# A change to a kernel

A Trainium2 kernel in raw Bass. Each change is traced through the code before it is run; then its result is given, and at the end why.

## The inputs

From the reference program:

~~~python
D_MODEL = 1024
BATCH = 1
SEQ = 256
DEPTH = 2
HEAD_DIM = 64
HEADS_PER_GROUP = 8
DILATION_GROUPS = ((128, 1), (512, 4), (2048, 16))
N_GROUPS = len(DILATION_GROUPS)
ATTN_WIDTH = N_GROUPS * HEADS_PER_GROUP * HEAD_DIM
ATTN_OUT_WIDTH = HEADS_PER_GROUP * HEAD_DIM
CONV_CH = D_MODEL
CONV_WIDTH = 31
D_FF = ((8 * D_MODEL // 3 + 255) // 256) * 256
IN_WIDTH = 3 * ATTN_WIDTH + 2 * CONV_CH + 2 * D_MODEL
ROPE_THETA = 10000.0
Q_BLOCK = 128
EPS = 1e-6
NEG = -1e30
RNN_WIDTH = 1024
RNN_BLOCKS = 16
RNN_CONV = 4
LRU_C = 8.0
NSA_HEADS = 16
NSA_KV_HEADS = 4
GQA_REP = NSA_HEADS // NSA_KV_HEADS
CMP_BLOCK = 32
CMP_STRIDE = 16
CMP_HIDDEN = 128
SLC_BLOCK = 64
SLC_TOPK = 4
WINDOW = 256
Q_CHUNK = 64
FORCE_BONUS = 1.0e4
ROPE_THETA_2 = 500000.0
ROPE_DIM = HEAD_DIM // 4
SC_WIDTH = D_MODEL
SC_CONV = 3
D_FF_2 = 2816
FFN_CONV = 3
NEG_2 = -1e30
AB_SPLITS = (RNN_WIDTH, RNN_WIDTH, NSA_HEADS * HEAD_DIM) + (NSA_KV_HEADS * HEAD_DIM,) * 6 + (3 * NSA_HEADS,)
def setup_inputs(seed=0):
    out = dict(first_inputs(seed))
    for name, value in second_inputs(seed + 1).items():
        if name != "x":
            out[name + "_2"] = value
    return out
def setup_inputs(seed=0):
    import zlib
    import numpy as np
    out = dict(_drawn_inputs(seed))
    spreads = {}
    factors = {'ffn1_norm': 2.679,
     'mix_norm': 3.199,
     'q_norm': 8.0,
     'k_norm': 8.0,
     'conv_ln_g': 2.694,
     'ffn2_norm': 3.201,
     'norm_ffn_post_2': 3.105,
     'lru_b_r_2': 8.0,
     'lru_b_i_2': 8.0,
     'cmp_pe_k_2': 45.493,
     'cmp_pe_v_2': 8.0,
     'sc_conv_b_2': 6.031,
     'ffn_conv_b_2': 3.492}
    for name, (base, spread) in spreads.items():
        noise = np.random.default_rng([zlib.crc32(name.encode()), seed]).standard_normal(out[name].shape)
        drawn = base * np.exp(spread * noise) if base else spread * noise
        out[name] = __import__('jax').numpy.asarray(drawn.astype(out[name].dtype))
    for name, factor in factors.items():
        out[name] = (out[name] * factor).astype(out[name].dtype)
    return out
~~~

## The kernel

This version passes the check below. Parts that the changes do not touch are left out, as marked.

~~~python
import math
from contextlib import ExitStack
import numpy as np
import concourse.bass as bass
from concourse import mybir
ALU = mybir.AluOpType
ACT = mybir.ActivationFunctionType
F32 = mybir.dt.float32
F32R = mybir.dt.float32r
X_AXIS = mybir.AxisListType.X
P = 128
D_MODEL = 1024
SEQ = 256
DEPTH = 2
KT = D_MODEL // P
TT = SEQ // P
D_FF = 2816
FT = D_FF // P
HD = 64
# ... lines 20 to 22 left out
QT = GROUPS * GT
# ... lines 24 to 27 left out
NSA_HEADS = 16
NSA_KV = 4
# ... lines 30 to 45 left out
class Count:
    def __init__(self):
        self.count, self.now, self.per, self.before = {}, None, {}, {}
    def next(self, sem, k=1):
        self.count[sem.name] = n = self.count.get(sem.name, 0) + k
        return n if self.now is None else self.now * self.per[sem.name] + n
# ... lines 52 to 57 left out
        self.before = {name: self.count.get(name, 0) for name in self.per}
    def turned(self, number):
# ... lines 60 to 64 left out
def vector_columns():
# ... lines 66 to 74 left out
            n += width
    for name, width in (("c", KT), ("rnn_conv_w", KT * RNN_TAPS), ("rnn_conv_b", KT), ("b_r", KT), ("b_i", KT),
                        ("lam", KT), ("sc_conv_w", KT * SHORT_TAPS), ("sc_conv_b", KT), ("pe_k", CMP_BLOCK // 2),
                        ("pe_v", CMP_BLOCK // 2), ("wk2", P), ("wv2", HD)):
        at[name, 0] = n
        n += width
# ... lines 81 to 88 stand in the diff
                      ("cmp0", N_CMP), ("cmp1", N_CMP), ("seen0", 1), ("seen1", 1),
# ... lines 90 to 96 stand in the diff
    t = {}
    eye = np.eye(P, dtype=np.float64)
    t["identity"] = eye
    t["mean_all"] = np.full((P, P), 1.0 / D_MODEL)
    head = np.kron(np.eye(P // HD), np.ones((HD, HD)))
    t["mean_head"] = head / HD
    def rotation(half):
        r = np.zeros((HD, HD))
        for d in range(half):
            r[d + half, d] = -1.0
            r[d, d + half] = 1.0
        return r
    rot, rot16 = rotation(HD // 2), rotation(HD // 8)
    t["rot"] = np.kron(np.eye(2), rot)
    t["rot16"] = np.kron(np.eye(2), rot16)
    for par in range(2):
# ... lines 113 to 115 left out
        t[f"rotdup{par}"] = np.kron(pick, np.concatenate([rot16] * 2, 1))
# ... lines 117 to 122 left out
    half = HD // 8
    inv = np.power(np.float32(500000.0), -np.arange(half, dtype=np.float32) / np.float32(half))
    ang = (pos[:, None] * inv[None, :]).astype(np.float32).astype(np.float64)
    c, s = np.ones((HD, SEQ)), np.zeros((HD, SEQ))
    c[:2 * half] = np.tile(np.cos(ang).T, (2, 1))
    s[:2 * half] = np.tile(np.sin(ang).T, (2, 1))
    t["cos16"], t["sin16"] = np.tile(c, (2, 1)), np.tile(s, (2, 1))
    for q in range(TT):
# ... lines 131 to 144 left out
    t["one"] = np.ones((P, 1))
    t["eps"] = np.full((P, 1), EPS)
    return np.concatenate([t[n] for n in TABLES], 1).astype(np.float32)
def build(nc, x_in, weights, vecs_in, tables_in, bv_in, mod_in, out):
    with ExitStack() as ctx:
        def sb(name, *shape, dt=F32):
            return ctx.enter_context(nc.sbuf_tensor(name, [P, *shape], dt))
        def sem(name):
            return ctx.enter_context(nc.semaphore(name))
        x = sb("x", KT, SEQ)
# ... lines 155 to 160 stand in the diff
        h_hi = sb("h_hi", KT, SEQ, dt=F32R)
        h_lo = sb("h_lo", KT, SEQ, dt=F32R)
        vecs = sb("vecs", N_VEC)
        tabs = sb("tabs", N_TAB)
        gate_a = sb("gate_a", 2, SEQ)
        hid_hi = sb("hid_hi", 2, SEQ, dt=F32R)
        hid_lo = sb("hid_lo", 2, SEQ, dt=F32R)
        fpad = sb("fpad", 2, SHORT_TAPS - 1 + SEQ)
        mod_w = sb("mod_w_buf", MOD_BUF, TILE)
        modv = sb("modv", DEPTH, MOD_PARTS, KT)
        c_act = sb("c_act", KT, P // 4)
        mod_rows = sb("mod_rows", 2 * P)
        decay = sb("decay", KT)
        tiny = sb("tiny", 8, KT)
        nmax = sb("nmax", 2 * TT * NSA_HEADS)
        rsum = sb("rsum", 2 * TT * NSA_HEADS)
        rrec = sb("rrec", 2 * TT * NSA_HEADS)
        ARENA = 20750
        arena = sb("arena", ARENA)
# ... lines 180 to 194 left out
        vt = take(TT, QT * P)
# ... lines 196 to 201 left out
        y_tm = kf[:, 0:GT, :].rearrange("p a b -> p (a b)").rearrange("p (a b) -> p a b", a=TT)
        gmix = qf[:, 0:KT, :]
        q_root = nmax[:, TT * GH:TT * GH + QT * 2 * TT]
# ... lines 205 to 213 left out
        vsw = take(2, TT, NSA_KV * HD)
        glog = take(TT, 3 * NSA_HEADS)
# ... lines 216 to 235 left out
        y2t = it.rearrange("p a b -> p (a b)").rearrange("p (a b) -> p a b", a=TT)
# ... lines 237 to 239 left out
        bank = [ctx.enter_context(nc.psum_tensor(f"bank{i}", [P, 512], F32)) for i in range(8)]
        UP = 4
        def half(b, k):
            return bank[b][:, k * SEQ:(k + 1) * SEQ]
        def two(ap):
            return ap.rearrange("p (a b) -> p a b", a=2)
        def tab(name):
            at, width = TABLES[name]
            return tabs[:, at:at + width]
# ... lines 249 to 251 left out
        def rows(ap, n):
            return ap[:, None, :].broadcast_to([P, n, ap.shape[-1]])
        def cols(ap, n):
            return ap[:, :, None].broadcast_to([P, ap.shape[1], n])
# ... lines 256 to 267 left out
        hi_ready = sem("weight_high_parts_ready")
        lo_ready = [sem(f"weight_low_part_ready{i}") for i in range(SPLIT)]
        w_used = sem("weight_tiles_used")
        pair_full = sem("pair_in_psum")
        pair_free = [sem(f"pair_bank_free{i}") for i in range(2)]
        dve_link = sem("dve_result_written")
        act_link = sem("act_result_written")
# ... lines 275 to 280 stand in the diff
        x_ready = sem("x_tiles_updated")
        y_pair = sem("mixer_output_pair_taken")
        y_down = sem("ffn_output_bank_taken")
        gate_ready = sem("activated_gate_ready")
        gate_copied = sem("gate_tile_copied")
        gate_convolved = sem("gate_tile_convolved")
# ... lines 287 to 363 left out
        units = TT * GH
        LN_MEAN, LN_VAR = 2, 4
        nsa_units = TT * NSA_HEADS
        @block.sync
        def _(sp):
            w = Count()
            sp.dma_start(x[:, :, :], x_in).then_inc(x_loaded, 16)
            sp.dma_start(tabs[:, 0:NORM_TAB], tables_in[:, 0:NORM_TAB]).then_inc(x_loaded, 16)
            sp.dma_start(vecs[:, :], vecs_in).then_inc(vecs_loaded, 16)
            for n in range(RAW):
                sp.dma_start(w_raw[:, n, :], weights[n]).then_inc(w_full[n], 16)
                if n == SPLIT - 1:
                    sp.dma_start(tabs[:, NORM_TAB:], tables_in[:, NORM_TAB:]).then_inc(tabs_loaded, 16)
# ... lines 377 to 395 left out
        def _(pe):
# ... lines 397 to 400 left out
            def mm(o, lhs, rhs, start=True, stop=True, sig=None, share=False):
                ins = pe.matmul(o, lhs, rhs, start=start, stop=stop, skip_group_check=share)
                if sig is not None:
                    ins.then_inc(sig, 1)
                elif state["release"]:
                    ins.then_inc(w_used, 1)
                    state["release"] = False
                return ins
# ... lines 409 to 416 left out
            def product(o, n, k, hi, lo, first, last, sig=None, share=False):
                at = slice(k * P, k * P + P)
                mm(o, w_hi[:, n, at], hi, first, False, share=share)
                mm(o, w_hi[:, n, at], lo, False, False, share=share)
                mm(o, w_lo[:, n, at], hi, False, last, sig, share)
# ... lines 422 to 428 left out
            def column(o, each=None, sig=None, order=range(KT), hi=h_hi, lo=h_lo):
                n = slot()
                for k, kt in enumerate(order):
                    if each is not None:
                        pe.wait_ge(each, w.next(each))
                    product(o, n, kt, hi[:, kt, :], lo[:, kt, :], k == 0, k == KT - 1,
                            sig if k == KT - 1 else None)
                slot_done()
            def column_pair(each=None, frees="pair", order=range(KT)):
# ... lines 438 to 448 stand in the diff
                    pe.wait_ge(hid_ready, w.next(hid_ready))
                    for m in range(KT):
                        product(half(m // 2, m % 2), n, m, hid_hi[:, par, :], hid_lo[:, par, :],
                                j == 0 and m % 2 == 0, last, down_full if last and m % 2 else None, share=True)
                    slot_done()
                column_pair(h_ready, None)
                if mod:
                    mod_tiles(2)
                column_pair(None, None)
                if mod:
                    mod_cols()
# ... lines 460 to 466 left out
                w.turned((FT - 2) // 2)
                state["tile"], state["pair"] = t0 + 3 * (FT - 2), p0 + FT - 2
                down(FT - 1, (FT - 1) % 2, last=True)
            def token_product(o, tok, kt, n, at, first, last, sig=None):
                mm(o, h_hi[:, kt, tok], w_hi[:, n, at], first, False, share=True)
                mm(o, h_lo[:, kt, tok], w_hi[:, n, at], False, False, share=True)
                mm(o, h_hi[:, kt, tok], w_lo[:, n, at], False, last, sig, share=True)
            def token_pair():
                b = pair_bank()
                for c in range(2):
                    n = slot()
                    for tt in range(TT):
                        for k in range(KT // 2):
                            last = c == 1 and k == KT // 2 - 1
                            token_product(bank[b][:, tt * SEQ:(tt + 1) * SEQ], slice(tt * P, (tt + 1) * P),
                                          c * KT // 2 + k, n, slice(k * SEQ, (k + 1) * SEQ),
                                          (c, tt, k) == (0, 0, 0), last, pair_full if last and tt == TT - 1 else None)
                    slot_done()
            def branch_gates():
                b = pair_bank()
                n = slot()
                for tt in range(TT):
                    for kt in range(KT):
                        token_product(bank[b][:, tt * SEQ:tt * SEQ + 3 * NSA_HEADS], slice(tt * P, (tt + 1) * P), kt, n,
                                      slice(kt * P, kt * P + 3 * NSA_HEADS), (tt, kt) == (0, 0), kt == KT - 1,
                                      pair_full if (tt, kt) == (TT - 1, KT - 1) else None)
                slot_done()
            def turn(o, src, sig=None):
                ins = pe.transpose(o, src, tab("identity"))
                if sig is not None:
                    ins.then_inc(sig, 1)
            def first_mixer(l):
                if l == 0:
                    pe.wait_ge(tabs_loaded, w.next(tabs_loaded, 16))
                for m in range(KT):
                    column_pair(h_ready if m == 0 else None)
                    if m == 0:
                        mod_tiles(2)
                    if m == 1:
                        mod_cols()
                def qk_stats(i):
# ... lines 508 to 513 left out
                    if i < QT // 2:
                        for c in range(2):
                            for qt in range(TT):
                                at = (c * TT + qt) * 2
                                mm(bank[6][:, at:at + 2], sq_buf[:, i % 2, c * SEQ + qt * P:c * SEQ + (qt + 1) * P],
                                   tab("mean_head")[:, 0:P:HD], sig=hm_full if (c, qt) == (1, TT - 1) else None)
                    else:
                        mm(bank[6][:, :], tab("mean_head"), sq_buf[:, i % 2, :], sig=hm_full)
                    mm(bank[7][:, :], tab("rot"), z_buf[:, i % 2, :], sig=rot_full)
                for i in range(QT):
# ... lines 524 to 526 left out
                    if i in (QT // 2, QT - 3):
                        mod_tiles(3, 3)
                mod_tiles(2, 3)
                for i in range(QT // 2):
# ... lines 531 to 533 left out
                    if i == 2:
                        mod_cols(3)
# ... lines 536 to 538 left out
                def scores(u):
                    hd, qt = u // TT, u % TT
# ... lines 541 to 543 left out
                    for g in range(GROUPS):
                        k0, k1 = (0, SEQ) if g == 0 else (qt * P, (qt + 1) * P)
                        at = 0 if g == 0 else SEQ + (g - 1) * P
                        mm(bank[u % 2][:, at:at + k1 - k0],
                           qf[p0:p0 + HD, g * GT + hd // 2, qt * P:(qt + 1) * P],
                           kf[p0:p0 + HD, g * GT + hd // 2, k0:k1], sig=sc_full if g == GROUPS - 1 else None)
# ... lines 550 to 554 left out
                def values(u):
                    hd, qt = u // TT, u % TT
                    pe.wait_ge(pt_ready, w.next(pt_ready))
                    for b, (tt, g) in enumerate(((0, 0), (1, 0), (qt, 1), (qt, 2))):
                        mm(bank[6 + qt][:, hd * HD:(hd + 1) * HD], probs_t[:, u % 2, b * P:(b + 1) * P],
                           vt[:, tt, (g * GH + hd) * HD:(g * GH + hd + 1) * HD], b == 0, b == 3,
# ... lines 561 to 569 left out
                for i in range(KT):
                    column_pair()
                    if i == 1:
                        pe.wait_ge(ytm_ready, w.next(ytm_ready))
                        for qt in range(TT):
                            for b in range(GT):
                                turn(bank[2 + qt][:, b * P:(b + 1) * P], y_tm[:, qt, b * P:(b + 1) * P],
                                     yt_full if (qt, b) == (TT - 1, GT - 1) else None)
                    if i == LN_MEAN:
                        pe.wait_ge(conv_ready, w.next(conv_ready))
                        for kt in range(KT):
                            mm(half(6, 0), tab("mean_all"), conv[:, kt, :], kt == 0, kt == KT - 1,
                               cmean_full if kt == KT - 1 else None)
                    if i == LN_VAR:
                        pe.wait_ge(csq_ready, w.next(csq_ready))
                        for kt in range(KT):
                            mm(half(6, 1), tab("mean_all"), work[:, kt, :], kt == 0, kt == KT - 1,
                               cvar_full if kt == KT - 1 else None)
                    if i in (LN_VAR - 1, KT - 3):
                        mod_tiles(3)
                    if i == KT - 1:
                        mod_tiles(2)
                pe.wait_ge(ya_ready, w.next(ya_ready))
                for i in range(KT // 2):
                    b = pair_bank()
                    n = slot()
                    for c in range(2):
                        for kt in range(GT):
                            product(half(b, c), n, c * GT + kt, h_hi[:, kt, :], h_lo[:, kt, :], kt == 0,
                                    kt == GT - 1, pair_full if (c, kt) == (1, GT - 1) else None)
                    slot_done()
                mod_cols()
# ... lines 602 to 606 left out
            def mod_tiles(count, b=7):
                for _ in range(count):
                    n = state["mod"]
                    part, kt = divmod(n, KT)
                    state["mod"] += 1
                    if n == 0:
                        pe.wait_ge(c_ready, w.next(c_ready))
                    if kt == 0 and part:
                        pe.wait_ge(mod_ready, w.next(mod_ready))
                    pe.wait_ge(mod_w_full[n % MOD_BUF], w.next(mod_w_full[n % MOD_BUF], 16))
                    blocks = mod_w[:, n % MOD_BUF, :].rearrange("p (h j c) -> p j h c", h=2, j=4)
                    for j in range(4):
                        rows = slice(j * P // 4, (j + 1) * P // 4)
                        mm(bank[b][rows, 0:2 * P].rearrange("p (h c) -> p h c", h=2), c_act[:, kt, :], blocks[:, j],
                           kt == 0, kt == KT - 1, mod_w_used if j == 3 else None)
                    if kt == KT - 1:
                        pe.wait_ge(mod_w_used, n + 1)
                        pe.sem_inc(mod_row_full, 1)
            def mod_cols(b=7):
                pe.wait_ge(mod_row_taken, w.next(mod_row_taken))
                for h in range(2):
                    mm(bank[b][:, 2 * P + 4 * h:2 * P + 4 * h + 4], mod_rows[:, h * P:(h + 1) * P], tab("pick"),
                       sig=mod_col_full if h else None)
            def recurrent_nsa_mixer():
                column_pair(h_ready)
                mod_tiles(2)
                column_pair()
                mod_cols()
                column_pair()
                column_pair()
                for kind in range(2):
                    for g in range(NSA_KV):
                        mm(half(2 * kind + g // 2, g % 2), tab(f"dup{g % 2}"),
                           zk[:, kind, (g // 2) * SEQ:(g // 2 + 1) * SEQ],
                           sig=kdup_full if g == NSA_KV - 1 else None)
                column_pair()
                column_pair()
                def q_rotated(i):
                    if i >= 2:
                        pe.wait_ge(qrot_free, w.next(qrot_free))
                    mm(bank[6 + i % 2][:, :], tab("rot16"), qn[:, 2 * i:2 * i + 2, :].rearrange("p a b -> p (a b)"),
                       sig=qrot_full)
                def k_rotated(kind):
                    for g in range(NSA_KV):
                        src = zk[:, kind, (g // 2) * SEQ:(g // 2 + 1) * SEQ]
                        mm(half(g // 2, g % 2), tab(f"dup{g % 2}"), src)
                        mm(half(2 + g // 2, g % 2), tab(f"rotdup{g % 2}"), src,
                           sig=kr_full if g == NSA_KV - 1 else None)
# ... lines 655 to 675 left out
                for m in range(KT):
                    b = pair_bank()
                    product(half(b, 0), r_slot, m, h_hi[:, m, :], h_lo[:, m, :], True, True)
                    product(half(b, 1), i_slot, m, h_hi[:, m, :], h_lo[:, m, :], True, True, pair_full)
# ... lines 680 to 682 left out
                for kind in range(2):
                    for t in range(2):
# ... lines 685 to 687 left out
                        for k in range(KT):
# ... lines 689 to 691 left out
                            product(bank[b][:, at:at + (N_CMP + 1) * NSA_KV], n, k,
# ... lines 693 to 695 left out
                                    share=True)
# ... lines 697 to 700 left out
                mm(bank[6][:, 0:NSA_KV * N_CMP], vec("wk2", 0, 0, P), hk)
                pe.wait_ge(hrep_ready, w.next(hrep_ready))
                for g in range(NSA_KV):
                    mm(bank[6][:, HD + g * HD:HD + (g + 1) * HD], hrep[:, g].rearrange("p a b -> p (a b)"),
                       vec("wv2", 0, 0, HD), sig=cmp_full if g == NSA_KV - 1 else None)
# ... lines 706 to 712 left out
                for qt in range(TT):
                    for par in range(2):
                        for k in range(NSA_HEADS // 2):
                            hd = 2 * k + par
                            g, p0 = hd // NSA_REP, HD * par
                            mm(bank[par][:, k * CMP_ROOM:k * CMP_ROOM + N_CMP], q_half(qn, hd, qt),
                               kcmp[p0:p0 + HD, g * N_CMP:(g + 1) * N_CMP],
                               sig=cs_full if (par, k) == (1, NSA_HEADS // 2 - 1) else None)
# ... lines 721 to 728 left out
                    for g in range(NSA_KV):
                        mm(half(6 + g // 2, g % 2), pct[:, g * P:(g + 1) * P],
                           v4[:, g].rearrange("p a b -> p (a b)"), sig=co_full if g == NSA_KV - 1 else None)
                pe.wait_ge(co_free, w.next(co_free))
                def scores(u):
# ... lines 734 to 737 left out
                    for br in range(2):
                        mm(bank[u % 2][:, br * length:(br + 1) * length], q_half(qr, hd, qt),
                           kr[p0:p0 + HD, br, hd // NSA_REP, 0:length], sig=sc_full if br else None)
# ... lines 741 to 746 left out
                def values(u):
# ... lines 748 to 753 left out
                    for br in range(2):
                        for kt in range(qt + 1):
                            at = (r * 2 + br) * HD
                            mm(bank[6 + lot % 2][:, at:at + HD],
# ... lines 758 to 775 left out
                for i in range(KT // 2):
                    column_pair(None, y_pair)
            def short_conv_mixer():
                for m in range(KT):
                    column_pair(h_ready if m == 0 else None)
                for i in range(KT // 2):
                    column_pair(None, vc_sum)
# ... lines 783 to 809 stand in the diff
                mean_squares()
                mean_squares()
                ffn()
                mean_squares()
            assert state["mod"] == DEPTH * MOD_PARTS * KT
            assert state["tile"] == N_TILES, (state["tile"], N_TILES)
        @block.scalar
        def _(act):
# ... lines 818 to 839 left out
                b = UP + state["pair"] % 2
                state["pair"] += 1
                return b, pair_free[b - UP]
            def squares(src, ready):
                for kt in range(KT):
                    if kt % 2 == 0 and ready is not None:
# ... lines 846 to 852 stand in the diff
                    act.wait_ge(scaled, w.next(scaled))
                    act_f(h_hi[:, kt, :], work[:, kt, :], ACT.Identity,
                          bias=shift[:, kt:kt + 1] if shift is not None else 0.0).then_inc(high_ready, 1)
                w.skip(h_ready, KT)
            def split_high(raw, ready):
                for i in range(0, KT, 2):
                    act.wait_ge(ready, w.next(ready))
                    act_f(h_hi[:, i:i + 2, :], raw[:, i:i + 2, :], ACT.Copy).then_inc(high_ready, 1)
            def ffn_steps(step):
# ... lines 862 to 869 left out
                w.turned(FT // 2 - 1)
# ... lines 871 to 875 left out
            def plain_step(par, t):
                act.wait_ge(pair_full, w.next(pair_full))
                act_f(gate_a[:, par, :], half(UP + par, 0), ACT.Silu).then_inc(gate_ready, 1)
            def conv_step(par, t):
                act.wait_ge(pair_full, w.next(pair_full))
                act_f(fpad[:, par, SHORT_TAPS - 1:], half(UP + par, 0), ACT.Copy).then_inc(gate_copied, 1)
# ... lines 882 to 884 left out
            def heads(count, exponentials, turned, n_turned):
                for u in range(count + 1):
# ... lines 887 to 889 left out
                    if u >= 1:
                        act.wait_ge(pt_full, w.next(pt_full))
                        n = n_turned(u - 1)
                        act_f(turned[:, (u - 1) % 2, 0:n], bank[2 + (u - 1) % 2][:, 0:n], ACT.Copy).then_inc(pt_ready, 1)
            def first_mixer(l):
# ... lines 895 to 897 left out
                for m in range(KT):
                    b, _ = next_pair()
                    act_f(gate_a[:, m % 2, :], half(b, 1), ACT.Sigmoid,
                          bias=vec("b_in", l, KT + m)).then_inc(gate_ready, 1)
                    high_parts(state["tile"] + 2)
                def head_root(i):
                    act.wait_ge(hm_full, w.next(hm_full))
                    if i < QT // 2:
                        act_f(q_root[:, 4 * TT * i:4 * TT * (i + 1)], bank[6][:, 0:4 * TT], ACT.Sqrt, bias=tab("eps")
                              ).then_inc(hm_root, 1)
                    else:
                        act_f(root_buf[:, i % 2, :], bank[6][:, :], ACT.Sqrt, bias=tab("eps")).then_inc(hm_root, 1)
                for i in range(QT):
# ... lines 911 to 916 left out
                    for c in range(2):
                        bias = vec("b_in", l, 2 * KT + 2 * i + c)
                        act_f(z_buf[:, i % 2, c * SEQ:(c + 1) * SEQ], half(b, c), ACT.Identity, bias=bias)
                        ins = act_f(sq_buf[:, i % 2, c * SEQ:(c + 1) * SEQ], half(b, c), ACT.Square, bias=bias)
# ... lines 921 to 927 left out
                def exponential(u):
                    act_f(probs[:, u % 2, :], scores_s[:, u % 2, :], ACT.Exp, bias=nmax[:, u:u + 1],
                          accum_out=rsum[:, u:u + 1]).then_inc(p_ready, 1)
                heads(units, exponential, probs_t, lambda u: 4 * P)
                for i in range(KT):
                    b, free = next_pair()
                    for c in range(2):
                        ins = act_f(gates[:, 2 * i + c, :], half(b, c), ACT.Sigmoid,
                                    bias=vec("b_in", l, 2 * KT + 2 * QT + 2 * i + c))
                    ins.then_inc(free, 1)
                    if i == LN_VAR - 1:
                        act.wait_ge(centred, w.next(centred))
                        act_f(work[:, :, :], conv, ACT.Square).then_inc(csq_ready, 1)
                    if i == LN_VAR:
                        act.wait_ge(cvar_full, w.next(cvar_full))
                        act_f(rinv[:, :], half(6, 1), ACT.Sqrt, bias=tab("eps")).then_inc(croot, 1)
                    if i == LN_VAR + 1:
                        act.wait_ge(cnorm, w.next(cnorm))
                        for kt in range(KT):
                            ins = act_f(work[:, kt, :].rearrange("p (h a l) -> p h a l", h=2, l=2),
                                        conv[:, kt, :].rearrange("p (a h l) -> p h a l", h=2, l=2), ACT.Silu,
                                        scale=vec("conv_ln_g", l, kt), bias=vec("conv_ln_b", l, kt))
                        ins.then_inc(csilu, 1)
                act.wait_ge(yt_full, w.next(yt_full))
                for qt in range(TT):
# ... lines 953 to 955 left out
                act_f(h_hi[:, GT:, :], work[:, GT:, :], ACT.Copy).then_inc(high_ready, 1)
                for i in range(KT // 2):
                    next_pair(1, wait=i == KT // 2 - 1)
                act_f(h_hi[:, 0:GT, :], work[:, 0:GT, :], ACT.Copy).then_inc(high_ready, 1)
# ... lines 960 to 964 left out
            def recurrent_nsa_mixer():
# ... lines 966 to 987 left out
                for m in range(KT):
                    b, free = next_pair(0)
                    act_f(th[:, m, :], half(b, 0), ACT.Sigmoid, bias=vec("b_r", 0, m)).then_inc(act_link, 1)
                    act_f(it[:, m, :], half(b, 1), ACT.Sigmoid, bias=vec("b_i", 0, m)).then_inc(free, 1)
# ... lines 992 to 1004 left out
                act_f(work[:, :, :], th, ACT.Sqrt, scale=-4.0).then_inc(amp_ready, 1)
# ... lines 1006 to 1010 left out
                for kind in range(2):
                    at = kind * SEQ + (N_CMP + 1) * NSA_KV
                    ins = act_f(hb[:, kind:kind + 1], bank[b][:, at:at + 1], ACT.Identity,
                                bias=tiny[:, 6, kind:kind + 1])
                ins.then_inc(act_link, 1)
                act.wait_ge(act_link, w.next(act_link))
                for kind, o, ready in ((0, hk, hk_ready), (1, hv, hv_ready)):
                    at = kind * SEQ + NSA_KV
                    src = bank[b][:, at:at + NSA_KV * N_CMP].rearrange("p (n g) -> p g n", g=NSA_KV)
                    act_f(o.rearrange("p (g n) -> p g n", g=NSA_KV), src, ACT.Gelu_apprx_tanh,
                          bias=hb[:, kind:kind + 1]).then_inc(ready, 1)
# ... lines 1022 to 1024 left out
                for qt in range(TT):
# ... lines 1026 to 1029 left out
                def exponentials(u):
                    length = (u // NSA_HEADS + 1) * P
                    for br in range(2):
                        k = 2 * u + br
                        ins = act_f(p2[:, u % 2, br * length:(br + 1) * length],
                                    s2[:, u % 2, br * length:(br + 1) * length], ACT.Exp, bias=nmax[:, k:k + 1],
# ... lines 1036 to 1044 left out
            def short_conv_mixer():
                for m in range(KT):
                    b, _ = next_pair()
                    act_f(gate_a[:, m % 2, :], half(b, 0), ACT.Copy).then_inc(gate_copied, 1)
# ... lines 1049 to 1066 left out
            for r in range(2):
                for k in range(0, KT, 4):
                    ins = act_f(x[:, k:k + 4, :].rearrange("p k (a h l) -> p h k a l", h=2, l=2)[:, r],
                                work[:, k:k + 4, r * P:(r + 1) * P].rearrange("p k (a l) -> p k a l", l=2), ACT.Copy)
# ... lines 1071 to 1081 left out
        def _(dve):
# ... lines 1083 to 1085 left out
            def first_vectors():
# ... lines 1087 to 1094 left out
                v.reciprocal(s, s).then_inc(dve_link, 1)
# ... lines 1096 to 1132 left out
            def skip_pairs(n, tiles=2):
                for _ in range(n):
                    next_pair(tiles, False)
            def h_low(kt, shift=0.0, done=h_ready):
                dve.wait_ge(high_ready, w.next(high_ready))
                v.scalar_tensor_tensor(h_lo[:, kt, :], work[:, kt, :], shift, h_hi[:, kt, :].bitcast(F32),
# ... lines 1139 to 1160 stand in the diff
            def split_low(raw, done):
                for kt in range(KT):
                    if kt % 2 == 0:
                        dve.wait_ge(high_ready, w.next(high_ready))
                    v.tensor_tensor(h_lo[:, kt, :], raw[:, kt, :], h_hi[:, kt, :].bitcast(F32), ALU.subtract
# ... lines 1166 to 1175 stand in the diff
                for kt in range(0, KT, 2):
                    ins = v.tensor_tensor(x[:, kt:kt + 2, :], x[:, kt:kt + 2, :], work[:, kt:kt + 2, :], ALU.add)
                    if done is x_ready or kt == KT - 2:
                        ins.then_inc(done, 1)
            def hidden(par):
                g, b = gate_a[:, par, :], UP + par
                dve.wait_ge(gate_ready, w.next(gate_ready))
                v.tensor_tensor(hid_hi[:, par, :], g, half(b, 1), ALU.mult)
                v.tensor_tensor(g, g, half(b, 1), ALU.mult).then_inc(dve_link, 1)
# ... lines 1185 to 1201 left out
            def ffn_steps(l=None, mod=False):
# ... lines 1203 to 1217 left out
                w.turned(FT // 2 - 1)
# ... lines 1219 to 1237 left out
            def depthwise(taps, src, dst, weight, bias):
                for m0 in range(0, KT, 2):
                    v.memset(tiny[:, 7, :], 0.0).then_inc(dve_link, 1)
                    dve.wait_ge(dve_link, w.next(dve_link))
                    for k in range(taps):
                        for m in (m0, m0 + 1):
# ... lines 1244 to 1247 left out
                            if k == 0:
                                ins = v.tensor_scalar(dst[:, m, :], src[:, m, k:k + SEQ], tap, bias(m),
# ... lines 1250 to 1256 left out
            def first_mixer(l):
# ... lines 1258 to 1267 left out
                for m in range(KT):
# ... lines 1269 to 1271 left out
                    for r in range(2):
                        at = slice(r * P, (r + 1) * P)
                        ins = v.scalar_tensor_tensor(
                            tokens[:, r], half(b, 0)[:, at].rearrange("p (a l) -> p a l", l=2), vec("b_in", l, m),
# ... lines 1276 to 1286 left out
                def q_or_k(i):
                    gain, dst = ("q", qf) if i < QT // 2 else ("k", kf)
# ... lines 1289 to 1292 left out
                    else:
                        dve.wait_ge(hm_root, w.next(hm_root))
                        v.reciprocal(root, root)
                    low_parts(state["tile"] + 2)
                    dve.wait_ge(rot_full, w.next(rot_full))
                    v.scalar_tensor_tensor(two(t2), two(bank[7][:, :]), vec(gain + "_gain_swapped", l, g),
                                           rows(tab("sin"), 2), ALU.mult, ALU.mult).then_inc(rot_free, 1)
                    v.scalar_tensor_tensor(two(z), two(z), vec(gain + "_gain", l, g), rows(tab("cos"), 2),
# ... lines 1301 to 1316 left out
                v.reciprocal(q_root, q_root).then_inc(dve_link, 1)
# ... lines 1318 to 1321 left out
                for i in range(QT // 2):
                    b, free = next_pair(2 if i else 0)
                    v.tensor_tensor(vt[:, :, i * SEQ:(i + 1) * SEQ], two(bank[b][:, :]),
                                    rows(v_bias[:, i * SEQ:(i + 1) * SEQ], TT), ALU.add).then_inc(free, 1)
# ... lines 1326 to 1330 left out
                for u in range(units):
                    dve.wait_ge(sc_full, w.next(sc_full))
                    hd, qt = u // TT, u % TT
                    for g, (a0, a1) in enumerate(((0, 2 * P), (2 * P, 3 * P), (3 * P, 4 * P))):
                        at = (g * GT + hd // 2) * 2 * TT + qt * 2 + hd % 2
                        ins = v.scalar_tensor_tensor(scores_s[:, u % 2, a0:a1], bank[u % 2][:, a0:a1],
                                                     q_root[:, at:at + 1], tab(f"mask{qt}")[:, a0:a1],
# ... lines 1338 to 1345 left out
                v.reciprocal(rrec[:, 0:units], rsum[:, 0:units]).then_inc(dve_link, 1)
                dve.wait_ge(dve_link, w.next(dve_link))
                for qt in range(TT):
                    share = rrec[:, 0:units].rearrange("p (h t) -> p t h", t=TT)[:, qt]
                    ins = v.tensor_tensor(y_tm[:, qt, :].rearrange("p (h d) -> p h d", h=GH),
                                          bank[6 + qt][:, :].rearrange("p (h d) -> p h d", h=GH),
                                          cols(share, HD), ALU.mult)
                ins.then_inc(ytm_ready, 1)
                some_taps(TAPS_GATES)
                for i in range(1, KT):
# ... lines 1356 to 1359 left out
                    if i == LN_MEAN:
                        dve.wait_ge(cmean_full, w.next(cmean_full))
                        v.tensor_tensor(conv, conv, half(6, 0)[:, None, :].broadcast_to([P, KT, SEQ]), ALU.subtract
                                        ).then_inc(centred, 1)
                    if i == LN_VAR:
                        dve.wait_ge(croot, w.next(croot))
                        v.reciprocal(rinv[:, :], rinv[:, :]).then_inc(dve_link, 1)
                        dve.wait_ge(dve_link, w.next(dve_link))
                        v.tensor_tensor(conv, conv, rows(rinv[:, :], KT), ALU.mult).then_inc(cnorm, 1)
                dve.wait_ge(yt_full, w.next(yt_full))
                for qt in range(TT):
# ... lines 1371 to 1376 left out
                v.tensor_tensor(h_lo[:, GT:, :], work[:, GT:, :], h_hi[:, GT:, :].bitcast(F32), ALU.subtract
# ... lines 1378 to 1419 left out
            def recurrent_nsa_mixer():
# ... lines 1421 to 1441 left out
                def rotate_q(i):
                    dve.wait_ge(qrot_full, w.next(qrot_full))
                    t = two(rtmp[:, i % 2, :])
                    v.tensor_tensor(t, two(bank[6 + i % 2][:, :]), rows(tab("sin16"), 2), ALU.mult).then_inc(qrot_free, 1)
# ... lines 1446 to 1456 left out
                for kind in range(2):
                    skip_pairs(2)
                    dve.wait_ge(kr_full, w.next(kr_full))
                    for b in range(2):
# ... lines 1461 to 1463 left out
                        v.tensor_tensor(o, two(bank[b][:, :]), rows(tab("cos16"), 2), ALU.mult).then_inc(dve_link, 1)
# ... lines 1465 to 1490 left out
                v.tensor_tensor(it, it, work[:, :, :], ALU.mult).then_inc(dve_link, 1)
# ... lines 1492 to 1520 left out
                for qt in range(TT):
# ... lines 1522 to 1538 left out
                    v.reciprocal(rc, sm).then_inc(dve_link, 1)
                    dve.wait_ge(dve_link, w.next(dve_link))
                    gate = glog[:, qt, :].rearrange("p (h b) -> p b h", b=3)[:, 0]
                    v.scalar_tensor_tensor(rc, rc, tab(f"seen{qt}"), gate, ALU.mult, ALU.mult).then_inc(dve_link, 1)
# ... lines 1543 to 1550 left out
                dve.wait_ge(co_free, w.next(co_free, TT))
                def add_branches(lot):
# ... lines 1553 to 1555 left out
                    v.reciprocal(rrec[:, k0:k0 + n], rsum[:, k0:k0 + n]).then_inc(dve_link, 1)
# ... lines 1557 to 1572 left out
                for u in range(nsa_units):
# ... lines 1574 to 1577 left out
                    v.scalar_tensor_tensor(s, bank[u % 2][:, 0:2 * length].rearrange("p (b k) -> p b k", b=2), SCALE,
                                           rows(tab(f"causal{qt}"), 2), ALU.mult, ALU.add).then_inc(sc_free, 1)
# ... lines 1580 to 1775 left out
~~~

## The check

Each version is built for the chip and then run in the instruction-level simulator with its race detector on. The run must end, and the outputs must be finite and agree with the reference within bounds. A version can fail by a data race, a semaphore race, a deadlock, NaN or inf, wrong values, a read of memory that it has not written, or a refusal by the build. The simulator fills memory that was never written with NaN and refuses most reads of bytes that still belong to an earlier tile.

## Change 1, to the kernel above

~~~diff
--- before.py
+++ after.py
@@ -81,8 +81,8 @@
     return at, n
 VEC, N_VEC = vector_columns()
 TABLES, N_TAB = {}, 0
-for _name, _width in (("mean_all", P), ("one", 1), ("eps", 1),
-                      ("identity", P), ("mean_head", P), ("rot", P), ("rot16", P),
+for _name, _width in (("mean_all", P), ("one", 1), ("eps", 1), ("identity", P),
+                      ("mean_head", P), ("rot", P), ("rot16", P),
                       ("dup0", P), ("dup1", P), ("rotdup0", P), ("rotdup1", P),
                       ("cos", SEQ), ("sin", SEQ), ("cos16", SEQ), ("sin16", SEQ),
                       ("mask0", 4 * P), ("mask1", 4 * P), ("causal0", P), ("causal1", 2 * P),
@@ -90,7 +90,7 @@
                       ("own_rep", NSA_REP), ("pick", 4)):
     TABLES[_name] = (N_TAB, _width)
     N_TAB += _width
-NORM_TAB = P + 2
+NORM_TAB = 2 * P + 2
 def residue_order():
     return np.arange(SEQ).reshape(SEQ // 4, 2, 2).transpose(1, 0, 2).reshape(-1)
 def shape_tables():
@@ -155,6 +155,7 @@
         work = sb("work", KT, SEQ)
         work_row = work[:, :, :].rearrange("p k t -> p (k t)")
         rinv = sb("rinv", SEQ)
+        root_tok = sb("root_tok", TT)
         w_raw = sb("w_raw", RAW, TILE)
         w_hi = sb("w_hi", SPLIT, TILE, dt=F32R)
         w_lo = sb("w_lo", SPLIT, TILE, dt=F32R)
@@ -275,6 +276,8 @@
         pool_link = sem("pool_result_written")
         sq_ready = sem("squares_ready")
         stat_full = sem("mean_square_in_psum")
+        recip_ready = sem("reciprocal_root_ready")
+        spread_ready = sem("reciprocal_root_spread_in_psum")
         root_ready = sem("root_ready")
         scaled = sem("tile_scaled_by_rinv")
         h_ready = sem("normed_tile_ready")
@@ -438,11 +441,18 @@
                 b = pair_bank(frees)
                 column(half(b, 0), each, order=order)
                 column(half(b, 1), sig=pair_full, order=order)
-            def mean_squares():
+            def mean_squares(mods=0):
                 for kt in range(KT):
                     pe.wait_ge(sq_ready, w.next(sq_ready))
-                    mm(half(6, 0), tab("mean_all"), work[:, kt, :], kt == 0, kt == KT - 1,
-                       stat_full if kt == KT - 1 else None)
+                    for tt in range(TT):
+                        mm(bank[6][:, SEQ + tt:SEQ + tt + 1], work[:, kt, tt * P:(tt + 1) * P],
+                           tab("mean_all")[:, 0:1], (kt, tt) == (0, 0), kt == KT - 1,
+                           stat_full if (kt, tt) == (KT - 1, TT - 1) else None, share=True)
+                mod_tiles(mods)
+                pe.wait_ge(recip_ready, w.next(recip_ready))
+                for tt in range(TT):
+                    mm(half(6, 0)[:, tt * P:(tt + 1) * P], root_tok[:, tt:tt + 1].broadcast_to([P, P]), tab("identity"),
+                       sig=spread_ready if tt == TT - 1 else None)
             def ffn(mod=False):
                 def down(j, par, last=False):
                     n = slot()
@@ -783,27 +793,25 @@
                 for i in range(KT // 2):
                     column_pair(bgv_ready if i == 0 else None, y_pair)
             for l in range(DEPTH):
-                mean_squares()
+                mean_squares(2 if l else 0)
                 if l:
-                    mod_tiles(2)
                     mod_cols()
                     mod_tiles(6)
                 ffn(l > 0)
                 mod_tiles(3)
-                mean_squares()
-                mod_tiles(3)
+                mean_squares(2)
+                mod_tiles(1)
                 first_mixer(l)
                 mod_tiles(3)
-                mean_squares()
-                mod_tiles(3)
+                mean_squares(2)
+                mod_tiles(1)
                 ffn(True)
                 mod_tiles(3)
-                mean_squares()
-                mod_tiles(3)
+                mean_squares(2)
+                mod_tiles(1)
             for l in range(DEPTH):
-                mean_squares()
+                mean_squares(2 if l == 0 else 0)
                 if l == 0:
-                    mod_tiles(2)
                     mod_cols()
                     mod_tiles(6)
                 recurrent_nsa_mixer() if l == 0 else short_conv_mixer()
@@ -846,7 +854,7 @@
                         act.wait_ge(ready, w.next(ready))
                     act_f(work[:, kt, :], src[:, kt, :], ACT.Square).then_inc(sq_ready, 1)
                 act.wait_ge(stat_full, w.next(stat_full))
-                act_f(rinv[:, :], half(6, 0), ACT.Sqrt, bias=tab("eps")).then_inc(root_ready, 1)
+                act_f(root_tok[:, :], bank[6][:, SEQ:SEQ + TT], ACT.Sqrt, bias=tab("eps")).then_inc(root_ready, 1)
             def norm(ready, shift):
                 squares(x, ready)
                 for kt in range(KT):
@@ -1139,22 +1147,22 @@
                                        ALU.add, ALU.subtract).then_inc(done, 1)
             def norm(gain, shift=None):
                 dve.wait_ge(root_ready, w.next(root_ready))
-                v.reciprocal(rinv[:, :], rinv[:, :]).then_inc(dve_link, 1)
-                dve.wait_ge(dve_link, w.next(dve_link))
+                v.reciprocal(root_tok[:, :], root_tok[:, :]).then_inc(recip_ready, 1)
+                dve.wait_ge(spread_ready, w.next(spread_ready))
                 for kt in range(KT + 2):
                     if kt < KT:
-                        v.scalar_tensor_tensor(work[:, kt, :], x[:, kt, :], gain[:, kt:kt + 1], rinv[:, :],
+                        v.scalar_tensor_tensor(work[:, kt, :], x[:, kt, :], gain[:, kt:kt + 1], half(6, 0),
                                                ALU.mult, ALU.mult).then_inc(scaled, 1)
                     if kt >= 2:
                         h_low(kt - 2, 0.0 if shift is None else shift[:, kt - 2:kt - 1])
             def final_norm(l):
                 gain = vec("final_norm", l, 0, KT)
                 dve.wait_ge(root_ready, w.next(root_ready))
-                v.reciprocal(rinv[:, :], rinv[:, :]).then_inc(dve_link, 1)
-                dve.wait_ge(dve_link, w.next(dve_link))
+                v.reciprocal(root_tok[:, :], root_tok[:, :]).then_inc(recip_ready, 1)
+                dve.wait_ge(spread_ready, w.next(spread_ready))
                 for kt in range(KT):
                     o = x if l == 0 else work
-                    ins = v.scalar_tensor_tensor(o[:, kt, :], x[:, kt, :], gain[:, kt:kt + 1], rinv[:, :],
+                    ins = v.scalar_tensor_tensor(o[:, kt, :], x[:, kt, :], gain[:, kt:kt + 1], half(6, 0),
                                                  ALU.mult, ALU.mult)
                     if l or kt % 2:
                         ins.then_inc(scaled if l else x_ready, 1)
@@ -1166,10 +1174,10 @@
                                     ).then_inc(done, 1)
             def add_normed(gain, done):
                 dve.wait_ge(root_ready, w.next(root_ready))
-                v.reciprocal(rinv[:, :], rinv[:, :]).then_inc(dve_link, 1)
-                dve.wait_ge(dve_link, w.next(dve_link))
+                v.reciprocal(root_tok[:, :], root_tok[:, :]).then_inc(recip_ready, 1)
+                dve.wait_ge(spread_ready, w.next(spread_ready))
                 for kt in range(KT):
-                    ins = v.scalar_tensor_tensor(work[:, kt, :], y[:, kt, :], gain[:, kt:kt + 1], rinv[:, :],
+                    ins = v.scalar_tensor_tensor(work[:, kt, :], y[:, kt, :], gain[:, kt:kt + 1], half(6, 0),
                                                  ALU.mult, ALU.mult)
                 ins.then_inc(dve_link, 1)
                 dve.wait_ge(dve_link, w.next(dve_link))
~~~

### Trace

**Step 1. Hunks in order.**
- TABLES: the order is unchanged (`mean_all`, `one`, `eps`, `identity`); only the line break moves.
- `NORM_TAB` goes from 130 to 258, so the first table DMA also brings `identity`.
- New SBUF `root_tok` [128, 2] fp32.
- New semaphores `recip_ready` and `spread_ready`.
- PE `mean_squares(mods)`: sums go to bank 6 columns 256 and 257, then optional `mod_tiles`, a wait on `recip_ready`, and two matmuls into bank 6 columns 0..255.
- PE main loops: some `mod_tiles` calls move inside `mean_squares`.
- ACT `squares`: Sqrt of two PSUM columns into `root_tok`.
- DVE `norm`, `final_norm`, `add_normed`: reciprocal of `root_tok`, a wait on `spread_ready`, then `half(6, 0)` replaces `rinv` as an operand.

**Step 2. Is `identity` loaded before its first use?** Offsets: `mean_all` 0..127, `one` 128, `eps` 129, `identity` 130..257. `tabs[:, 0:NORM_TAB]` covers 0..257 in the DMA that counts on `x_loaded`. The ACT lines that wait on `x_loaded` are left out. The first matmul already needs `mean_all` from that same DMA, and the first Sqrt needs `eps` from it. `identity` comes with them, and the later DMA starts at 258. Nothing is lost.

**Step 3. Is the sum right with two interleaved groups in one bank?** For kt=0, tt=0, start is True: per the Trainium skill's PSUM page the bits of the whole 2 KiB bank are cleared in the quadrants written, here all four. For kt=0, tt=1, start is False and column 257's bit is clear, so it overwrites. For kt=3 both columns add. At kt=7 both stop, and `stat_full` comes from (7, 1). The output is `work[:, kt, 128 tokens].T @ mean_all[:, 0:1]`, [128 tokens, 1], each entry 1/1024 times the sum of squares. The disjoint columns make this idiom sound.

**Step 4. Is the spread right?** The stationary operand is `root_tok[:, tt:tt+1].broadcast_to([P, P])`, a free step of 0 with partitions in dim 0. The moving operand is `identity`. out[m, n] = sum over k of r[k]·I[k, n] = r[n], written to columns tt·128 onward. That is the former `rinv` layout. Each matmul starts and stops its own group; the second clears bits only, not data. The Trainium skill does not say that a zero step is refused for a stationary operand; a step of 0 fits the general step/count form.

**Step 5. Chain PE → ACT → DVE → PE.** PE raises `stat_full`; ACT writes `root_tok` and raises `root_ready`; DVE waits on it, takes the reciprocal in place and raises `recip_ready`; PE waits and writes columns 0..255, raising `spread_ready` on tt=1. Matmuls complete in order, so tt=0 is done too. DVE waits on `spread_ready`. ACT's read of bank 6 ended before `root_ready`, so the spread does not meet it. The next Sqrt into `root_tok` follows a later `stat_full`, which is behind the spread's read on PE. One increment and one wait per norm on each new semaphore: ordered.

**Step 6. Can `mod_tiles(mods)` before the `recip_ready` wait block?** It uses bank 7. It waits on `mod_ready` only at kt=0 of a part. From the printed calls in layer 0: 3 + 2 + 1, then 2 in `first_mixer`, making 8 before `mod_cols()`. The inner 2 are tiles 3 and 4 of that part. For layer 1's first norm they are the last two before `mod_cols`, which still comes after the spread. PE thus needs nothing there that DVE would give only after the norm. Lines 460 to 466 are left out, and the verdict does not rest on them.

**Step 7. New DVE operand.** `scalar_tensor_tensor(work, x, gain, half(6, 0))` has one PSUM tensor input, one SBUF tensor and a pointer scalar. One PSUM tensor input is allowed. The output is SBUF fp32. Legal.

**Step 8. How long does DVE now hold bank 6, and who writes it next?** Formerly DVE read `rinv` in SBUF. Now bank 6 is read through all eight tiles. Take each user.

`norm`: the eight scaled reads precede the last `h_low`, whose `h_ready` the next `column` takes for every tile (`pe.wait_ge(each, ...)` over eight kt). The mixers and the FFN touch bank 6 only after that. `mod_tiles(1)` uses bank 7 and `down` uses banks 0..3. This user is ordered.

`add_normed`: after eight reads, `ins.then_inc(dve_link, 1)` and a wait on it precede the first `x_ready`. The next squares come after that, so this user is ordered as well.

`final_norm(0)`: here `o = x` and `if l or kt % 2: ins.then_inc(scaled if l else x_ready, 1)`. With l=0, `x_ready` rises after kt=1, 3, 5 and 7, between the reads.

**Step 9. Following `final_norm(0)` into layer 1.** On DVE: tile 0 reads `half(6, 0)`; tile 1 reads it and raises `x_ready`; tiles 2..7 still have six reads to go. On ACT, `squares(x, ready)` waits on `ready` at even kt, so four waits match the four increments. After the first it writes `work[:, 0, :]` and raises `sq_ready`.

On PE, after layer 0's last `mean_squares(2)` and `mod_tiles(1)`, l=1 opens with `mean_squares(2 if l else 0)`. Its first act is `pe.wait_ge(sq_ready, ...)`, then a matmul into `bank[6][:, 256:257]` with start=True, all 128 partitions.

Is there an edge from DVE's tiles 2..7 to that matmul? The only path is `x_ready` from tile 1 via `sq_ready` from kt=0. It covers reads 0 and 1 alone. At kt=2, the path covers reads up to tile 3, while 4..7 may be in flight; by kt=6 all are covered. `mod_tiles(1)` waits for its weights on bank 7 and gives no such edge on the printed lines.

**Step 10. Do different columns save it?** The write is at columns 256 and 257, the read at 0..255: the same 2 KiB bank and the same four quadrants. The PSUM page says that a TensorE write beside a VectorE read in one bank × quadrant is a collision even at disjoint columns, and that the guard must be by bank, not address. In time the overlap is likely: one Square and a tiny matmul fit within the remaining six DVE tiles.

**Step 11. Remaining places.** `final_norm(1)` writes `work` and signals `scaled`. ACT's reorder copies fill `x` in two r passes over all tiles before any second-half square; pass r=0 already reads tiles 4..7. Its waits are left out, but valid data there implies that all eight reads are done. `root_tok` adds 8 bytes per partition, which is small. `rinv` remains for the convolution norm.

**Step 12. Weighing.** The arithmetic, the operands and the new semaphores hold. The fault is the early `x_ready` in `final_norm(0)`: PE's first mean-square matmul of layer 1 is unordered with DVE's reads of tiles 2..7 in bank 6. No deadlock or unwritten read competes with it. Forecast: a PSUM bank conflict reported as a data race at the border between layer 0 and layer 1. The remaining doubt is whether the detector judges by bank.

Verdict before the run: it fails with a data race (chance of passing: 14 in 100).

### Result

The version failed with a data race.

~~~text
PsumBankConflict: PSUM bank conflict (core 0): PE WRITE(bank6) and the earlier DVE READ(bank6) both use PSUM bank 6, partitions 0-31, and nothing orders them: the earlier instruction is DVE instruction #883 and engine PE is only synchronized with DVE instructions through #877.
Prior Instruction I-15020 : DVE TensorScalarPtr out=[dt.float32@x_set+1792:[[2048, 128], [1, 256]]] in=[dt.float32@x_set+1792:[[2048, 128], [1, 256]], dt.float32@vecs_set+31:[[1424, 128], [1, 1]], dt.float32@bank6_set:[[512, 128], [1, 256]]] op0=AluOpType.mult reverse0=False op1=AluOpType.mult reverse1=False apply_transpose=False is_tensor_scalar_addr=False is_scalar_tensor_tensor=True is_tensor_tensor_scan=False negate_second_output=False  update:S[x_tiles_updated]++1
Current Instruction I-3884 :  PE Matmult wait:S[squares_ready]>=33 out=[dt.float32@bank6_set+256:[[512, 128], [1, 1]]] in=[dt.float32@tabs_set:[[3626, 128], [1, 1]], dt.float32@work_set:[[2048, 128], [1, 128]]] start_tensor_calc=True stop_tensor_calc=False tile_size=(128, 128) tile_position=(0, 0) 
~~~

## Trying a fix

Steps 8 to 10 found it. DVE #883 reads `bank6` for tile 7 (`x_set+1792`, 1792/256); #877 is tile 1, whose `x_ready` leads to PE's `squares_ready>=33`, the first square after four norms of eight. The repair must hold back every `x_ready` in `final_norm(0)`.

~~~diff
--- before.py
+++ after.py
@@ -1165,6 +1165,10 @@
                     ins = v.scalar_tensor_tensor(o[:, kt, :], x[:, kt, :], gain[:, kt:kt + 1], half(6, 0),
                                                  ALU.mult, ALU.mult)
-                    if l or kt % 2:
-                        ins.then_inc(scaled if l else x_ready, 1)
+                    if l or kt == KT - 1:
+                        ins.then_inc(scaled if l else dve_link, 1)
+                if l == 0:
+                    dve.wait_ge(dve_link, w.next(dve_link))
+                    for _ in range(KT // 2):
+                        dve.sem_inc(x_ready, 1)
             def split_low(raw, done):
                 for kt in range(KT):
~~~

DVE now waits for tile 7's completion before any of the four `x_ready` increments, so ACT's first square and PE's matmul follow all eight reads of bank 6. The count stays four, and those increments need nothing from ACT or PE, so no cycle arises. `dve.sem_inc` follows the printed `pe.sem_inc` after a wait. The remaining risk is that call on DVE, or a second fault in layer 1 or the left-out lines, which the early stop hid. Chance of passing: 84 in 100.

The patched version deadlocked.

~~~text
DeadlockException: Deadlock detected!
simulate(): machine quiescent with 31 timeline(s) still parked — deadlock:
  core 0 I-12824: parked on SemWait { wait: SyncWait { sync_type: semaphore, id: 125, ant_name: Some("tile_scaled_by_rinv"), wait_mode: sem_ge_imm, wait_value: Some(57), wait_reg: None }, receive_overhead_ns: 8 }
  core 0 I-12826: parked on DeviceAcquire { device: Engine { engine: Activation, component: WAIT_STAGE }, role: OTHER, parts: DeviceParts { mask: 65535, mode: 0 } }
  core 0 I-12828: parked on DeviceAcquire { device: Engine { engine: Activation, component: WAIT_STAGE }, role: OTHER, parts: DeviceParts { mask: 65535, mode: 0 } }
  core 0 I-12830: parked on DeviceAcquire { device: Engine { engine: Activation, component: WAIT_STAGE }, role: OTHER, parts: DeviceParts { mask: 65535, mode: 0 } }
[cut]
~~~

### A second try, on top of the first

The first fault is gone: ACT got past both layers and hides no bank conflict there; a second fault shows. `scaled` rises by 8 in six `norm` calls and in `final_norm(1)`, 56 in all, so 57 is tile 0 of the second stack's first norm. ACT's Sqrt precedes it, so `spread_ready` is missing. The change made PE wait for `recip_ready` before `mod_cols()`, and put `mod_tiles(2)` before the spread. Likely DVE waits for those columns before `norm`, or the tiles' load waits for ACT; the message is cut and those lines are left out. At this ninth norm the spread must need ACT's root only and precede the tiles. PE therefore spreads the root, and DVE takes the reciprocal afterwards; the other norms keep the change.

~~~diff
--- before.py
+++ after.py
@@ -442,5 +442,5 @@
                 column(half(b, 0), each, order=order)
                 column(half(b, 1), sig=pair_full, order=order)
-            def mean_squares(mods=0):
+            def mean_squares(mods=0, root_only=False):
                 for kt in range(KT):
                     pe.wait_ge(sq_ready, w.next(sq_ready))
@@ -450,5 +450,8 @@
                            stat_full if (kt, tt) == (KT - 1, TT - 1) else None, share=True)
                 mod_tiles(mods)
-                pe.wait_ge(recip_ready, w.next(recip_ready))
+                if root_only:
+                    pe.wait_ge(root_ready, 4 * DEPTH + 1)
+                else:
+                    pe.wait_ge(recip_ready, w.next(recip_ready))
                 for tt in range(TT):
                     mm(half(6, 0)[:, tt * P:(tt + 1) * P], root_tok[:, tt:tt + 1].broadcast_to([P, P]), tab("identity"),
@@ -811,6 +814,7 @@
                 mod_tiles(1)
             for l in range(DEPTH):
-                mean_squares(2 if l == 0 else 0)
+                mean_squares(0, l == 0)
                 if l == 0:
+                    mod_tiles(2)
                     mod_cols()
                     mod_tiles(6)
@@ -1147,10 +1151,17 @@
                                        ALU.add, ALU.subtract).then_inc(done, 1)
             def norm(gain, shift=None):
-                dve.wait_ge(root_ready, w.next(root_ready))
-                v.reciprocal(root_tok[:, :], root_tok[:, :]).then_inc(recip_ready, 1)
+                number = w.next(root_ready)
+                root_only = number == 4 * DEPTH + 1
+                dve.wait_ge(root_ready, number)
+                if not root_only:
+                    v.reciprocal(root_tok[:, :], root_tok[:, :]).then_inc(recip_ready, 1)
                 dve.wait_ge(spread_ready, w.next(spread_ready))
+                if root_only:
+                    v.reciprocal(rinv[:, :], half(6, 0)).then_inc(dve_link, 1)
+                    dve.wait_ge(dve_link, w.next(dve_link))
+                factor = rinv[:, :] if root_only else half(6, 0)
                 for kt in range(KT + 2):
                     if kt < KT:
-                        v.scalar_tensor_tensor(work[:, kt, :], x[:, kt, :], gain[:, kt:kt + 1], half(6, 0),
+                        v.scalar_tensor_tensor(work[:, kt, :], x[:, kt, :], gain[:, kt:kt + 1], factor,
                                                ALU.mult, ALU.mult).then_inc(scaled, 1)
                     if kt >= 2:
~~~

PE can now spread after ACT's Sqrt and then run the two tiles and `mod_cols()` without anything from DVE's norm, which breaks either likely cycle. Both sides pick out norm 9, after four norms in each of two layers, and both skip one `recip_ready`. The risk is that left-out code also counts on `root_ready`, or that a later norm or bank 6 user holds a fault that the deadlock hid. No new buffer is needed. Chance of passing: 77 in 100.

The patched version passed the check.

The pass confirms both faults gone, but not which likely cycle caused the deadlock; that cause guessed at left-out lines. The printed part of the deadlock message shows only ACT's wait, so it does not show whether DVE stood at its wait for `spread_ready` or at an earlier one. The patch cures both, giving up the scaling's overlap with ACT's squares in `final_norm(0)`, and two-column reciprocals and early `mod_tiles(2)` at one norm. It was not run on a chip. "must hold back every `x_ready`" and "must need ACT's root only" overstate: a PE guard, and another order if only `mod_cols()` blocked, remain possible.

## Why change 1 failed

The deciding rule is in the Trainium skill's PSUM page: two engines must not use one bank and quadrant at once, even at disjoint columns. Before the change the scaling read `rinv` in SBUF, so early signalling left bank 6 free. On a chip an overlap raises `PSUM_COLLISION` and can corrupt the read. Whether these accesses overlap in time was not run.

The deadlock follows another rule: when an engine gains a wait on a second engine, no wait that the second must pass first may depend on work that the first does only after its new wait. Before the change PE's mean squares waited on ACT's squares alone, so `mod_tiles` and `mod_cols()` followed without anything from DVE's norm.

The trace in hindsight. Steps 9 and 10 decided the first fault, and the patched version keeps that reading. Step 6 did not look at the second loop's first norm, where `mod_cols()` came only after the `recip_ready` wait. Step 12's sentence that no deadlock competes was false: the first try met one at that norm, and changing that norm alone removed it. The DVE and loading lines that order that norm are left out, so the runs do not show which wait closed the cycle.

The first message settles step 12's doubt about the detector: it judges by bank and partitions, not by columns.

Step 10's likely overlap in time is an estimate, not run. Step 8 relied partly on left-out mixer and FFN lines, and step 11 on left-out ACT waits. Step 11 raised `final_norm(1)` without calling it a fault, and the patched version passes with its early `scaled` signals unchanged.

To carry over. When an operand moves from SBUF into PSUM, find every signal raised before the last read of it, and follow each to any other engine's next read or write in the same bank and quadrant, whatever its columns. When an engine gains a wait, check at every call that nothing the awaited engine needs first stands behind that wait.
